# A change to a kernel

A Trainium2 kernel in raw Bass for eight cores. Each change is traced through the code before it is run; then its result is given, and at the end why.

## The inputs

From the reference program:

~~~python
D_MODEL = 1024
BATCH = 16
SEQ = 2048
DEPTH = 1
CTX_LEN = 256
GRID_W = 64
D_FOURIER = 512
N_FOURIER_GROUPS = 4
FOURIER_GROUP = D_FOURIER // N_FOURIER_GROUPS
D_RET = 512
N_RET_HEADS = 4
RET_HEAD_DIM = D_RET // N_RET_HEADS
D_MIX = D_FOURIER + D_RET
IN_SPLITS = (D_FOURIER, 2 * D_FOURIER, 2 * D_FOURIER + D_RET,
             2 * D_FOURIER + 2 * D_RET, 2 * D_FOURIER + 3 * D_RET)
D_IN = 2 * D_FOURIER + 4 * D_RET
RET_CHUNK = 128
ROPE_BASE = 10000.0
QK_SCALE = RET_HEAD_DIM ** -0.5
EPS = 1e-6
def setup_inputs(seed: int = 0) -> dict:
    key = jax.random.key(seed)
    ks = jax.random.split(key, 16)
    n = jax.random.normal
    base_gamma = 1.0 - 2.0 ** (-5.0 - np.arange(N_RET_HEADS, dtype=np.float32))
    base_logit = jnp.asarray(np.log(base_gamma / (1.0 - base_gamma)), jnp.float32)
    return {
        "x": n(ks[0], (BATCH, SEQ, D_MODEL), jnp.float32),
        "c": n(ks[1], (BATCH, D_MODEL), jnp.float32),
        "ctx": n(ks[2], (BATCH, CTX_LEN, D_MODEL), jnp.float32),
        "c_ctx": n(ks[3], (D_MODEL,), jnp.float32),
        "w_ada": n(ks[4], (DEPTH, D_MODEL, 3 * D_MODEL), jnp.float32) * (0.5 * D_MODEL ** -0.5),
        "b_ada": n(ks[5], (DEPTH, 3 * D_MODEL), jnp.float32) * 0.01,
        "g_pre": 1.0 + 0.02 * n(ks[6], (DEPTH, D_MODEL), jnp.float32),
        "g_post": 1.0 + 0.02 * n(ks[7], (DEPTH, D_MODEL), jnp.float32),
        "w_in": n(ks[8], (DEPTH, D_MODEL, D_IN), jnp.float32) * D_MODEL ** -0.5,
        "w_fourier": n(ks[9], (DEPTH, N_FOURIER_GROUPS, FOURIER_GROUP, FOURIER_GROUP), jnp.float32) * FOURIER_GROUP ** -0.5,
        "decay_logit": base_logit[None, None, :] + 0.05 * n(ks[10], (DEPTH, 2, N_RET_HEADS), jnp.float32),
        "ret_gn_gain": 1.0 + 0.02 * n(ks[11], (DEPTH, D_RET), jnp.float32),
        "w_out": n(ks[12], (DEPTH, D_MIX, D_MODEL), jnp.float32) * D_MIX ** -0.5,
    }
~~~

## The kernel

This version passes the check below. Parts that the changes do not touch are left out, as marked.

~~~python
import numpy as np
from contextlib import ExitStack
import concourse.bass as bass
import concourse.mybir as mybir
from concourse.bass_utils import run_bass_kernel_spmd
F32 = mybir.dt.float32
BF16 = mybir.dt.bfloat16
I32 = mybir.dt.int32
ALU = mybir.AluOpType
ACTF = mybir.ActivationFunctionType
N_CORES = 8
NB = 2
L = 2048
D = 1024
LC = 256
NT = L // 128
QK_SCALE = 128.0 ** -0.5
EPS = 1e-6
TOT = 205 * 1024
def host_consts():
    c = {}
    c["c_ident"] = np.eye(128, dtype=np.float32)
# ... lines 23 to 33 left out
    K = np.zeros((16, 4, 2, 2, 16, 4))
# ... lines 35 to 39 left out
    KE = np.zeros((16, 4, 2, 2, 16))
# ... lines 41 to 54 left out
    COS = np.concatenate([cosr, cosc], axis=1)
    SIN = np.concatenate([-sinr, -sinc, sinr, sinc], axis=1)
# ... lines 57 to 69 left out
    c["c_qn"] = np.tile(np.concatenate([m + 1, 128 - m])[None, :], (128, 1)).astype(np.float32)
    return c
def head_columns():
    d = np.arange(128).reshape(2, 2, 32).transpose(1, 0, 2).reshape(128)
    cols = [np.arange(1024)]
    for h in range(4):
        for i, order in ((0, d), (1, d), (2, np.arange(128)), (3, np.arange(128))):
            cols.append(1024 + 512 * i + 128 * h + order)
    return np.concatenate(cols)
CONST_SHAPES = {"c_ident": [128, 128], "c_R1": [128, 2048], "c_M": [128, 288], "c_CS": [128, 256],
                "c_cos": [128, 1024], "c_sin": [128, 2048], "c_pn": [128, 256], "c_idx": [128, 8],
                "c_qn": [128, 256]}
class Sems:
    def __init__(self, nc, stack, counted):
        self.nc, self.stack, self.counted = nc, stack, counted
        self.handle, self.total, self.value = {}, {}, {}
    def sem(self, name):
        if name not in self.handle:
            self.handle[name] = self.stack.enter_context(self.nc.semaphore("s_" + name))
            self.total[name] = 0
        return self.handle[name]
    def up(self, *event, by=1):
        h = self.sem(event[0])
        self.total[event[0]] += by
        assert event not in self.value, event
        self.value[event] = self.total[event[0]]
        return h
    def at(self, event):
        return 1 if self.counted is None else self.counted[event]
class Queue:
    def __init__(self, e, s):
        self.e, self.s, self.had = e, s, {}
    def wait_ge(self, *events):
        for event in events:
            if event is None:
                continue
            h, v = self.s.sem(event[0]), self.s.at(event)
            if self.had.get(event[0], 0) < v:
                self.had[event[0]] = v
                self.e.wait_ge(h, v)
class Banks:
    def __init__(self):
        self.freed_by = {}
    def take(self, k, *event):
        was = self.freed_by.get(k)
        self.freed_by[k] = event
        return was
class Ring:
    def __init__(self, *banks):
        self.banks, self.n = banks, 0
    def next(self):
        self.n += 1
        return self.banks[self.n % len(self.banks)]
class Mem:
    def __init__(self, nc, st):
        def din(name, shape):
            return nc.dram_tensor(name, shape, F32, kind="ExternalInput").ap()
# ... lines 127 to 140 left out
        self.out = nc.dram_tensor("out", [NB, L, D], F32, kind="ExternalOutput").ap()
        self.gg_scr = nc.dram_tensor("gg_scr", [NB, 128, D], F32).ap()
        R = st.enter_context(nc.sbuf_tensor("R", [128, TOT // 2], BF16))
        self.R, self.R32, self.RI = R, R.bitcast(F32), R.bitcast(I32)
        self.ps = [st.enter_context(nc.psum_tensor("ps%d" % i, [128, 512], F32)) for i in range(8)]
# ... lines 146 to 148 left out
        take = self.take
# ... lines 150 to 191 left out
        self.DT = v16(o_DT, 512).rearrange("p (h n) -> p h n", h=4)
        self.QD = v16(o_QD, 1024).rearrange("p (h s n) -> p h s n", h=4, s=2)
        self.qn = v32(o_qn, 256)
        self.R1 = v16(o_R1, 2048).rearrange("p (r c) -> p r c", r=16)
# ... lines 196 to 203 left out
        self.lg = v32(o_dl + 96, 8)
        self.gC = v32(o_dl + 128, 8)
        self.kq = v32(o_kq, 24)
        self.cT = v32(o_cT, 24)
# ... lines 208 to 213 left out
        self.shT = v32(o_shT, 24).rearrange("p (k r) -> p k r", k=8)
        self.S0 = [v32(o_S0 + b * 4096, 1024).rearrange("p (s h e) -> p s h e", s=2, h=4) for b in range(NB)]
        self.norm = {}
        for key, base, n_xt, tile in (("x0", P0, 8, 4), ("x1", P0 + 37504, 4, 4)):
# ... lines 218 to 231 left out
        self.X = [v16(take(1024), 512) for _ in range(4)]
# ... lines 233 to 242 left out
        self.S = v16(take(8192), 4096).rearrange("p (s c e) -> p s c e", s=2, c=16)
        self.PT = v16(take(4096), 2048).rearrange("p (c n) -> p c n", c=16)
        self.O = self.PT
        self.st = [[v32(take(512), 128) for _ in range(2)] for _ in range(2)]
        self.bn = v32(take(16 * 6 * 4), 96).rearrange("p (c s) -> p c s", c=16)
        self.rvar, self.rtA, self.rtB, self.rrs, self.mean, self.nb = [self.small(16) for _ in range(6)]
        assert self.off <= TOT, (self.off, TOT)
# ... lines 250 to 256 left out
    def take(self, nbytes):
        o = self.off
        self.off += (nbytes + 63) // 64 * 64
        return o
    def v16(self, o, n):
        return self.R[:, o // 2: o // 2 + n]
    def v32(self, o, n):
        return self.R32[:, o // 4: o // 4 + n]
    def vi(self, o, n):
        return self.RI[:, o // 4: o // 4 + n]
    def small(self, n):
        o = self.take(4 * n)
        return self.v32(o, n), self.vi(o, n)
    def norm_bufs(self, base, n_xt):
        self.off = base
        b = {"xt": [self.v32(self.take(4096), 1024) for _ in range(n_xt)]}
        b["xn"] = [self.v16(self.take(2048), 1024) for _ in range(2)]
        b["junk"] = [self.v16(self.take(2048), 1024) for _ in range(2)] if n_xt == 8 else b["xn"]
        b["ssq"] = [self.v32(self.take(16), 4) for _ in range(2)]
        b["var"], b["tA"], b["tB"] = [self.small(4) for _ in range(3)]
        b["rs"] = [self.v32(self.take(16), 4) for _ in range(2)]
        assert self.off <= TOT
        return b
    def W(self, ic, c0, c1):
        if c1 <= 1024:
            return self.WINF[:, ic, c0:c1]
        h = (c0 - 1024) // 512
        return self.WINR[h][:, ic, c0 - 1024 - 512 * h:c1 - 1024 - 512 * h]
def n_groups(key):
    return (4, 4) if key[0] == "x" else (1, 2)
def hT_bank(key, g):
    return 0 if key[0] == "c" else 4 * (g % 2)
def sp_program(q, s, M):
    dma = q.e.dma_start
    def norm_loads(key, src):
# ... lines 292 to 294 left out
        for g in range(n_g):
            for t in range(nt):
                slot = nt * (g % ring) + t
                if g >= ring:
                    q.wait_ge(("xn%d" % (t % 2), key, g - ring, t))
                elif key == "x1":
                    q.wait_ge(("OT", 0, 3, 0))
                elif key[0] == "c":
                    q.wait_ge(("xT", "x0", 3, 3))
                    if key == "c1":
# ... lines 305 to 311 left out
    def shuffles(b):
        for r in range(16):
            q.wait_ge(("X", b, r))
            dma(out=M.Xs[8 * r:8 * r + 8, :, :], in_=M.X[r % 4]).then_inc(s.up("shuf%d" % (r % 4), b, r, by=16), 16)
# ... lines 316 to 322 left out
    for b in range(NB):
        q.wait_ge(("gg", b, 1))
        dma(out=M.gg_scr[b], in_=M.ggt).then_inc(s.up("ggw", b, by=16), 16)
    for b in range(NB):
        dma(out=M.out[b], in_=M.x[b]).then_inc(s.up("xcopy%d" % b, b, by=16), 16)
        q.wait_ge(("ggw", b), ("OT", b, 3, 0))
        dma(out=M.GG, in_=M.gg_scr[b]).then_inc(s.up("ggr", b, by=16), 16)
        if b == 0:
            norm_loads("x1", M.x[1])
            shuffles(1)
    for b in range(NB):
        for t in range(NT):
            q.wait_ge(("oy%d" % (t % 8), b, t))
    q.wait_ge(("ggw", 1))
def pool_program(q, s, M):
    e, dma = q.e, q.e.dma_start
    for out, in_ in ((M.ident, M.cd["c_ident"]), (M.Mbf, M.cd["c_M"]), (M.CSbf, M.cd["c_CS"]),
                     (M.COS, M.cd["c_cos"].rearrange("p (t d) -> p t d", t=NT)),
                     (M.SIN, M.cd["c_sin"].rearrange("p (t d) -> p t d", t=NT)),
                     (M.wfbf, M.wf_d.rearrange("g c d -> c g d"))):
        dma(out=out, in_=in_).then_inc(s.up("const", s.total.get("const", 0), by=16), 16)
    wada_v = M.wada_d.rearrange("(k p) c -> p k c", p=128)
    win_v = M.win_d.rearrange("(k p) c -> p k c", p=128)
    for k in range(8):
        dma(out=M.WADA[:, k, :], in_=wada_v[:, k, 0:2048]).then_inc(s.up("wada", k, by=16), 16)
    def load_head(b, h):
        dma(out=M.WINR[h], in_=win_v[:, :, 1024 + 512 * h:1536 + 512 * h]).then_inc(s.up("winr%d" % h, b, by=16), 16)
    dma(out=M.WINF, in_=win_v[:, :, 0:1024]).then_inc(s.up("winf", by=16), 16)
    dma(out=M.R1, in_=M.cd["c_R1"].rearrange("p (r c) -> p r c", r=16)).then_inc(s.up("r1", by=16), 16)
    q.wait_ge(("x7", "x0", 3, 3))
    for h in range(4):
        load_head(0, h)
    for k in range(8):
        dma(out=M.WADG[:, k, :], in_=wada_v[:, k, 2048:3072]).then_inc(s.up("wadg", k, by=16), 16)
    for b in range(NB):
        def start(h):
            if (b, h) == (1, 0):
                q.wait_ge(("out", 0, 3, 0), ("G", 1, 3, 3), ("oy7", 0, 15), ("xT", "x1", 3, 3))
            elif h:
                q.wait_ge(("out", b, h - 1, 0))
            else:
                q.wait_ge(("S0", 1, 1), ("G", 0, 3, 3))
            q.wait_ge(("S0", b, 1))
            e.tensor_copy(out=M.S[:, 0, 0, :], in_=M.S0[b][:, 0, h, :])
            e.tensor_copy(out=M.S[:, 1, 15, :], in_=M.S0[b][:, 1, h, :]).then_inc(s.up("S0c", b, h), 1)
        def ST(h, sd, p):
            if sd == 0 and p == 0:
                start(h)
            for c, to in scan_steps(sd, p):
                q.wait_ge(("state%d" % sd, b, h, c))
                e.tensor_copy(out=M.S[:, sd, to, :], in_=M.st[sd][c % 2]).then_inc(s.up("cast%d" % sd, b, h, to), 1)
            if (h, sd, p) == (1, 1, 0):
                q.wait_ge(("rgate", b, 1, 3))
                dma(out=M.WOUT, in_=M.wout_d.rearrange("(k p) c -> p k c", p=128)).then_inc(s.up("wout", b, by=16), 16)
        retention_order(ST=ST)
        q.wait_ge(("xcopy%d" % b, b))
        for t in range(NT):
            q.wait_ge(("yn", b, t))
            dma(out=M.out[b, t * 128:(t + 1) * 128, :], in_=M.y[t % 8], accum_op=ALU.add).then_inc(
                s.up("oy%d" % (t % 8), b, t, by=16), 16)
        if b + 1 < NB:
            q.wait_ge(("oP", b, NT - 1, 1))
            for h in range(2):
                load_head(b + 1, h)
def pe_program(q, s, M):
    e, bank, ring = q.e, Banks(), Ring(2, 3)
    ps, psb, W = M.ps, M.psb, M.W
    def norm(key, hook=None):
        n_g, nt = n_groups(key)
        for g in range(n_g):
            bo = hT_bank(key, g)
            for k in range(4):
                q.wait_ge(bank.take(bo + k, "hT%d" % (k % 2), key, g, 2 * k + 1))
            if key == "x0" and g == 0:
                q.wait_ge(("const", 80))
            for t in range(nt):
                q.wait_ge(("xn%d" % (t % 2), key, g, t))
                xn = M.norm[key]["xn"][t % 2]
                for ic in range(8):
                    ins = e.transpose(out=psb[bo + ic // 2][:, (ic % 2) * 512 + t * 128:(ic % 2) * 512 + (t + 1) * 128],
                                      in_=xn[:, ic * 128:(ic + 1) * 128], identity=M.ident)
                ins.then_inc(s.up("xT", key, g, t), 1)
            if hook and g == 0:
                hook()
    def ada():
        q.wait_ge(("siluT",), ("wada", 7))
        q.wait_ge(bank.take(4, "ada"))
        for jc in range(16):
            for ic in range(8):
                ins = e.matmul(ps[4][:, jc * 3:jc * 3 + 3], M.WADA[:, ic, jc * 128:(jc + 1) * 128],
                               M.siluT[:, ic * 3:ic * 3 + 3], start=ic == 0, stop=ic == 7)
        ins.then_inc(s.up("adaP"), 1)
    def fourier(b):
        q.wait_ge(("winf",), ("r1",), ("hT0", "x%d" % b, 3, 5), ("hT1", "x%d" % b, 3, 7))
        def fproj(r):
            q.wait_ge(bank.take(r % 2, "U", b, r))
            for ic in range(8):
                ins = e.matmul(ps[r % 2][:, :], M.hT[:, ic, r:2048:16], W(ic, 0, 512), start=ic == 0, stop=ic == 7)
            ins.then_inc(s.up("fproj", b, r), 1)
        def st1(r):
            q.wait_ge(("U", b, r))
            q.wait_ge(bank.take(2 + r % 2, "X", b, r))
            e.matmul(ps[2 + r % 2][:, :], M.R1[:, r, :], M.U[r % 2], start=True, stop=True).then_inc(
                s.up("st1", b, r), 1)
        def fgate(k):
            g, tg, pg = k // 4, k % 4, 4 + k % 2
            q.wait_ge(bank.take(pg, "sf", b, k))
            for ic in range(8):
                ins = e.matmul(ps[pg][:, :], W(ic, 512 + g * 128, 512 + (g + 1) * 128),
                               M.hT[:, ic, tg * 512:(tg + 1) * 512], start=ic == 0, stop=ic == 7)
            ins.then_inc(s.up("fgate", b, k), 1)
        def E():
            q.wait_ge(bank.take(0, "YE", b))
            for g in range(4):
                ins = e.matmul(ps[0][:, g * 32:(g + 1) * 32], M.Xs[:, 0, g * 128:(g + 1) * 128], M.Mbf[:, 256:288],
                               start=True, stop=True)
            ins.then_inc(s.up("Ep", b), 1)
        def S2(g):
            for kq in range(4):
                q.wait_ge(bank.take(4 + kq, "Y", b, g, kq))
                for kk in range(4):
                    c0 = 0 if kq or kk else 128
                    ins = e.matmul(ps[4 + kq][:, kk * 128:(kk + 1) * 128],
                                   M.Xs[:, kq * 4 + kk, g * 128:(g + 1) * 128], M.Mbf[:, c0:c0 + 128],
                                   start=True, stop=True)
                ins.then_inc(s.up("S2", b, g, kq), 1)
        def G(g):
            q.wait_ge(("Y", b, g, 3), ("YE", b))
            for lp in range(4):
                q.wait_ge(bank.take(lp, "G", b, g, lp))
                q0, mir = 8 * (lp % 2), lp // 2
                e.matmul(ps[lp][:, :], M.ABm[:, g, 0, :], M.Yt[g][:, 0, q0:q0 + 8, mir:mir + 64],
                         start=True, stop=False)
                e.matmul(ps[lp][:, :], M.ABm[:, g, 1 + mir, :], M.Yt[g][:, 1, q0:q0 + 8, mir:mir + 64],
                         start=False, stop=True).then_inc(s.up("Gp", b, g, lp), 1)
# ... lines 458 to 477 left out
    def context(b):
        norm("c%d" % b)
        q.wait_ge(("winr0", 0), ("winr1", 0), ("winr2", 0), ("winr3", 0), ("hT0", "c%d" % b, 0, 5), ("hT1", "c%d" % b, 0, 7))
        for t in range(2):
            kb, vb = 4 + 2 * t, 5 + 2 * t
            q.wait_ge(bank.take(kb, "ckb", b, t), bank.take(vb, "cv", b, t))
            for h in range(4):
                for i, bk in ((1, kb), (2, vb)):
# ... lines 486 to 491 left out
        for sd in range(2):
            q.wait_ge(bank.take(sd, "S0", b, sd))
            kk = M.ckf if sd == 0 else M.ckb
            for h in range(4):
                for t in range(2):
                    ins = e.matmul(ps[sd][:, h * 128:(h + 1) * 128], kk[t][:, h * 128:(h + 1) * 128],
                                   M.cv[t][:, h * 128:(h + 1) * 128], start=t == 0, stop=t == 1)
            ins.then_inc(s.up("S0p", b, sd), 1)
    def gate():
        q.wait_ge(("wadg", 7), ("srep", 1))
        for b in range(NB):
            for half in range(2):
                bk = 1 + b * 2 + half
                q.wait_ge(bank.take(bk, "gg", b, half))
                for ic in range(8):
                    ins = e.matmul(ps[bk][:, :], M.srep[:, ic, b, :], M.WADG[:, ic, half * 512:half * 512 + 512],
                                   start=ic == 0, stop=ic == 7)
                ins.then_inc(s.up("ggp", b, half), 1)
    def retention(b):
        def P(h, t):
            q.wait_ge(("winr%d" % h, b if h < 2 else 0))
            q.wait_ge(bank.take(t % 2, "qkv", b, h, t))
            for ic in range(8):
                ins = e.matmul(ps[t % 2][:, 0:384], M.hT[:, ic, t * 128:(t + 1) * 128],
                               W(ic, 1024 + h * 512, 1408 + h * 512), start=ic == 0, stop=ic == 7)
            ins.then_inc(s.up("proj", b, h, t), 1)
        def RG(h, tg):
            q.wait_ge(bank.take(tg % 2, "sg", b, h, tg))
            for ic in range(8):
                ins = e.matmul(ps[tg % 2][:, :], W(ic, 1408 + h * 512, 1536 + h * 512),
                               M.hT[:, ic, tg * 512:(tg + 1) * 512], start=ic == 0, stop=ic == 7)
            ins.then_inc(s.up("rgate", b, h, tg), 1)
        def X(h, p):
            q.wait_ge(("rot", b, h, p))
            k = ring.next()
            q.wait_ge(bank.take(k, "XT", b, h, p))
            for a in range(2):
                for c in range(4):
                    ins = e.transpose(out=psb[k][:, (a * 4 + c) * 128:(a * 4 + c + 1) * 128],
                                      in_=M.qkv[h % 2][:, 4 * p + c, a * 128:(a + 1) * 128], identity=M.ident)
            ins.then_inc(s.up("Xp", b, h, p), 1)
        def KV(h, sd, p):
            q.wait_ge(("KFB", b, h, p))
            k = ring.next()
            steps = scan_steps(sd, p)
            q.wait_ge(bank.take(k, "state%d" % sd, b, h, steps[-1][0]))
            for c, _ in steps:
                ins = e.matmul(ps[k][:, c % 4 * 128:(c % 4 + 1) * 128], M.qkv[h % 2][:, c, sd * 128:(sd + 1) * 128],
                               M.qkv[h % 2][:, c, 256:384], start=True, stop=True)
            ins.then_inc(s.up("KV%d" % sd, b, h, p), 1)
        def SC(h, p):
            q.wait_ge(("XT", b, h, p))
            k = ring.next()
            q.wait_ge(bank.take(k, "PT", b, h, p))
            for c in range(4):
                ins = e.matmul(ps[k][:, c * 128:(c + 1) * 128], M.QKT[:, p, 1, c, :], M.QKT[:, p, 0, c, :],
                               start=True, stop=True)
            ins.then_inc(s.up("score", b, h, p), 1)
        def O(h, p):
            q.wait_ge(("PT", b, h, p), ("QD", b, h, p), ("S0c", b, h))
            q.wait_ge(bank.take(4 + p, "On", b, h, p))
            for c in range(4 * p + 3, 4 * p - 1, -1):
                q.wait_ge(("cast0", b, h, c) if c else None, ("cast1", b, h, c) if c < 15 else None)
                o = ps[4 + p][:, c % 4 * 128:(c % 4 + 1) * 128]
                e.matmul(o, M.PT[:, c, :], M.qkv[h % 2][:, c, 256:384], start=True, stop=False)
                e.matmul(o, M.QFB[:, p, 0, c % 4, :], M.S[:, 0, c, :], start=False, stop=False)
                e.matmul(o, M.QFB[:, p, 1, c % 4, :], M.S[:, 1, c, :], start=False, stop=True).then_inc(
                    s.up("out", b, h, c), 1)
        def OTp(h, p):
            q.wait_ge(("On", b, h, p))
            k = ring.next()
            q.wait_ge(bank.take(k, "OT", b, h, p))
            for c in range(4):
                ins = e.transpose(out=psb[k][:, c * 128:(c + 1) * 128], in_=M.O[:, 4 * p + c, :], identity=M.ident)
            ins.then_inc(s.up("OTp", b, h, p), 1)
        retention_order(P=P, RG=RG, X=X, KV=KV, SC=SC, O=O, OTp=OTp)
    def out(b):
        q.wait_ge(("wout", b), ("OT", b, 3, 0))
        for t in range(NT):
            for half in range(2):
                k = (t % 4) * 2 + half
                q.wait_ge(bank.take(k, "osq", b, t, half))
                for kc in range(8):
                    ins = e.matmul(ps[k][:, :], M.mixT[:, kc, t * 128:(t + 1) * 128],
                                   M.WOUT[:, kc, half * 512:(half + 1) * 512], start=kc == 0, stop=kc == 7)
                ins.then_inc(s.up("oP", b, t, half), 1)
    q.wait_ge(("const", 80))
    for g in range(4):
        for sc in range(2):
            c0 = (g % 2) * 256 + sc * 128
            ins = e.matmul(ps[5 + g // 2][:, c0:c0 + 128], M.CSbf[:, sc * 128:(sc + 1) * 128], M.wfbf[:, g, :],
                           start=True, stop=True)
    ins.then_inc(s.up("ABp"), 1)
    bank.take(5, "AB", 1)
    bank.take(6, "AB", 3)
    norm("x0", hook=ada)
    for b in range(NB):
        fourier(b)
        if b == 0:
            for bb in range(NB):
                context(bb)
            gate()
        retention(b)
        out(b)
        if b + 1 < NB:
            norm("x%d" % (b + 1))
def scan_steps(sd, p):
    if sd == 0:
        return [(c, c + 1) for c in range(4 * p, 4 * p + 4) if c < 15]
    return [(c, c - 1) for c in range(4 * p + 3, 4 * p - 1, -1) if c > 0]
EARLY = {6: [("R", 0)], 8: [("X", 0)], 10: [("QD", 0), ("R", 1), ("KV", 0, 0)], 11: [("ST", 0, 0)], 12: [("X", 1)],
         13: [("QD", 1), ("R", 2), ("KV", 0, 1)], 14: [("SC", 0), ("ST", 0, 1)], 15: [("X", 2), ("PT", 0)],
         16: [("QD", 2), ("KV", 0, 2)], 17: [("R", 3), ("SC", 1), ("ST", 0, 2)], 18: [("PT", 1), ("SC", 2)],
         19: [("X", 3), ("PT", 2)]}
LATE = {0: [("QD", 3), ("KV", 1, 3), ("KV", 0, 3)], 1: [("ST", 1, 3), ("SC", 3), ("ST", 0, 3)],
        2: [("KV", 1, 2), ("PT", 3)], 3: [("ST", 1, 2), ("KV", 1, 1), ("O", 3)],
        4: [("ST", 1, 1), ("BN", 3), ("KV", 1, 0), ("O", 2)], 5: [("ST", 1, 0), ("BN", 2)], 6: [("O", 1)],
        7: [("BN", 1), ("O", 0)], 8: [("BN", 0)], 9: [("T",)], 10: [("N", 3)],
        11: [("N", 2), ("OTp", 3)], 12: [("N", 1), ("OT", 3), ("OTp", 2)], 13: [("N", 0), ("OT", 2), ("OTp", 1)],
        14: [("OT", 1), ("OTp", 0)], 15: [("OT", 0)]}
def retention_order(**parts):
    def do(name, *args):
        if name in parts:
            parts[name](*args)
    for n in range(5):
        for i in range(20):
            if n < 4 and i < 16:
                do("P", n, i)
            elif n < 3 and i >= 16:
                do("RG", n, i - 16)
            elif n == 4 and i % 2 == 0 and i < 8:
                do("RG", 3, i // 2)
            if n:
                for part in LATE.get(i, ()):
                    do(part[0], n - 1, *part[1:])
            if n < 4:
                for part in EARLY.get(i, ()):
                    do(part[0], n, *part[1:])
def act_program(q, s, M):
    e = q.e
    ring = Ring(2, 3)
    ps, psb = M.ps, M.psb
    def act(out, in_, func, **kw):
        return e.activation(out=out, in_=in_, func=func, **kw)
    def norm(key, hook=None):
        n_g, nt = n_groups(key)
        bufs, row = M.norm[key], (int(key[1]) if key[0] == "x" else 2)
        ring = len(bufs["xt"]) // nt
        dst = M.hT if key[0] == "x" else M.hTc
        def squares(g):
            if ring == 1 and g:
                q.wait_ge(("xT", key, g - 1, nt - 1))
            elif key == "c1":
                q.wait_ge(("xT", "c0", 0, 1))
            for t in range(nt):
                slot = nt * (g % ring) + t
                q.wait_ge(("x%d" % slot, key, g, t))
                if g * nt + t >= 2:
                    q.wait_ge(("ssq", key, g * nt + t - 2))
                act(bufs["junk"][t % 2], bufs["xt"][slot], ACTF.Square,
                    accum_out=bufs["ssq"][g % 2][:, t:t + 1]).then_inc(s.up("ssq", key, g * nt + t), 1)
        def scale(g):
            q.wait_ge(("rs", key, g))
            for t in range(0, nt, 2):
                before = (g, t - 2) if t else (g - 1, nt - 2) if g else None
                if before:
                    q.wait_ge(("xT", key, *before))
                act(bufs["xn"][0], bufs["xt"][nt * (g % ring) + t], ACTF.Copy,
                    scale=bufs["rs"][g % 2][:, t:t + 1]).then_inc(s.up("xn0", key, g, t), 1)
        def evict(g):
            bo = hT_bank(key, g)
            q.wait_ge(("xT", key, g, nt - 1), ("aff",))
            for ic in (0, 1, 4, 5):
                src = psb[bo + ic // 2][:, (ic % 2) * 512:(ic % 2) * 512 + nt * 128]
                act(dst[:, ic, g * nt * 128:(g + 1) * nt * 128], src, ACTF.Identity, scale=M.aT[:, ic, row:row + 1],
                    bias=M.shT[:, ic, row:row + 1]).then_inc(s.up("hT0", key, g, ic), 1)
        if ring == 2:
            squares(0)
            for g in range(n_g):
                scale(g)
                if g + 1 < n_g:
                    squares(g + 1)
                if g == 0 and hook:
                    hook()
                evict(g)
        else:
            for g in range(n_g):
                squares(g)
                scale(g)
                evict(g)
    def ada():
        act(M.siluT, M.cT, ACTF.Silu).then_inc(s.up("siluT"), 1)
    def fourier(b):
        def sf(k):
            q.wait_ge(("fgate", b, k))
            act(M.mixT[:, k // 4, k % 4 * 512:(k % 4 + 1) * 512], ps[4 + k % 2][:, :],
                ACTF.Silu).then_inc(s.up("sf", b, k), 1)
# ... lines 689 to 701 left out
        for g in range(4):
            act(M.Yt[g][:, :, :, 64], ps[0][:, g * 32:(g + 1) * 32].rearrange("p (s q) -> p s q", s=2),
                ACTF.Copy).then_inc(s.up("YE", b) if g == 3 else s.up("YE_", b, g), 1)
        for g in range(4):
            for kq in range(4):
# ... lines 707 to 711 left out
    def context(b):
        norm("c%d" % b)
        for t in range(2):
            q.wait_ge(("ckv", b, t))
            if b:
                q.wait_ge(("S0p", 0, 1))
            q.wait_ge(("G", 0, 3, 3))
            act(M.cv[t], ps[5 + 2 * t][:, :], ACTF.Copy).then_inc(s.up("cv", b, t), 1)
        for sd in range(2):
            q.wait_ge(("S0p", b, sd))
            act(M.S0[b][:, sd, :, :], ps[sd].rearrange("p (h e) -> p h e", h=4), ACTF.Copy).then_inc(
                s.up("S0", b, sd), 1)
    def retention(b):
        def P(h, t):
            if t == 0:
                if h >= 2:
                    q.wait_ge(("out", b, h - 2, 0))
                elif h == 0:
                    q.wait_ge(("G", b, 3, 3))
                    if b == 0:
                        q.wait_ge(("ggp", 1, 1), ("S0p", 1, 1))
            q.wait_ge(("proj", b, h, t))
            act(M.qkv[h % 2][:, t, :], ps[t % 2][:, 0:384], ACTF.Copy).then_inc(s.up("qkv", b, h, t), 1)
        def RG(h, tg):
            q.wait_ge(("rgate", b, h, tg))
            act(M.mixT[:, 4 + h, tg * 512:(tg + 1) * 512], ps[tg % 2][:, :], ACTF.Silu).then_inc(
                s.up("sg", b, h, tg), 1)
        def X(h, p):
            q.wait_ge(("Xp", b, h, p))
            if h:
                q.wait_ge(("score", b, h - 1, p), ("QD", b, h - 1, p))
            elif b == 0 and p == 0:
                q.wait_ge(("ggw", 1))
            k = ring.next()
# ... lines 746 to 751 left out
        def N(h, p):
            q.wait_ge(("nb", b, h))
            for c in range(4 * p, 4 * p + 4):
                ins = act(M.O[:, c, :], ps[4 + p][:, c % 4 * 128:(c % 4 + 1) * 128], ACTF.Identity,
                          scale=M.rrs[0][:, c:c + 1], bias=M.nb[0][:, c:c + 1])
            ins.then_inc(s.up("On", b, h, p), 1)
        def used(*_):
            ring.next()
        retention_order(P=P, RG=RG, X=X, N=N, KV=used, SC=used, OTp=used)
    def out(b):
        for t in range(NT):
            y = M.y[t % 8]
            if t == 0:
                q.wait_ge(("OT", b, 3, 0), ("ggr", b))
            if t >= 8:
                q.wait_ge(("oy%d" % (t % 8), b, t - 8))
            if t >= 8 and t % 4 == 0:
                q.wait_ge(("ors", b, t // 4 - 2))
            for half in range(2):
# ... lines 771 to 778 left out
    act(M.e1, M.dl, ACTF.Exp, scale=-1.0).then_inc(s.up("e1"), 1)
    q.wait_ge(("e1",))
    act(M.spl, M.e1, ACTF.Ln, bias=1.0).then_inc(s.up("spl"), 1)
    q.wait_ge(("lg",))
    act(M.gC, M.lg, ACTF.Exp, scale=128.0)
    for h in range(4):
        for sd in range(2):
# ... lines 786 to 808 left out
def dve_program(q, s, M):
    e = q.e
    ring = Ring(2, 3)
    ps, psb = M.ps, M.psb
    step = [0]
    def tt(out, in0, in1, op):
        return e.tensor_tensor(out=out, in0=in0, in1=in1, op=op)
    def ts(out, in0, s1, s2, op0, op1=None):
        if op1 is None:
            return e.tensor_scalar(out=out, in0=in0, scalar1=s1, scalar2=None, op0=op0)
        return e.tensor_scalar(out=out, in0=in0, scalar1=s1, scalar2=s2, op0=op0, op1=op1)
    def stt(out, in0, sc, in1, op0, op1):
        return e.scalar_tensor_tensor(out=out, in0=in0, scalar=sc, in1=in1, op0=op0, op1=op1)
    def chain(ins):
        step[0] += 1
        ins.then_inc(s.up("chain", step[0]), 1)
        q.wait_ge(("chain", step[0]))
    def rsqrt(var, out, tA, tB):
        v, vi = var
        a, ai = tA
        b = tB[0]
        chain(e.tensor_scalar(out=ai, in0=vi, scalar1=1, scalar2=None, op0=ALU.arith_shift_right))
        chain(e.tensor_scalar(out=ai, in0=ai, scalar1=-1, scalar2=1597463007, op0=ALU.mult, op1=ALU.add))
        for it in range(3):
            chain(tt(b, a, a, ALU.mult))
            chain(tt(b, b, v, ALU.mult))
            chain(ts(b, b, -0.5, 1.5, ALU.mult, ALU.add))
            if it < 2:
                chain(tt(a, a, b, ALU.mult))
        return tt(out, a, b, ALU.mult)
    def cut(t, n):
        return t[0][:, 0:n], t[1][:, 0:n]
    def norm(key, hook=None):
        n_g, nt = n_groups(key)
        bufs, row = M.norm[key], (int(key[1]) if key[0] == "x" else 2)
        ring = len(bufs["xt"]) // nt
        dst = M.hT if key[0] == "x" else M.hTc
        var, tA, tB = [cut(bufs[n], nt) for n in ("var", "tA", "tB")]
        def rstd(g):
            q.wait_ge(("ssq", key, g * nt + nt - 1))
            chain(ts(var[0], bufs["ssq"][g % 2][:, 0:nt], 1.0 / D, EPS, ALU.mult, ALU.add))
            rsqrt(var, bufs["rs"][g % 2][:, 0:nt], tA, tB).then_inc(s.up("rs", key, g), 1)
        def scale(g):
            q.wait_ge(("rs", key, g))
            for t in range(1, nt, 2):
                before = (g, t - 2) if t > 1 else (g - 1, nt - 1) if g else None
                if before:
                    q.wait_ge(("xT", key, *before))
                ts(bufs["xn"][1], bufs["xt"][nt * (g % ring) + t], bufs["rs"][g % 2][:, t:t + 1], None,
                   ALU.mult).then_inc(s.up("xn1", key, g, t), 1)
        def evict(g):
            bo = hT_bank(key, g)
            q.wait_ge(("xT", key, g, nt - 1), ("aff",))
            for ic in (2, 3, 6, 7):
                src = psb[bo + ic // 2][:, (ic % 2) * 512:(ic % 2) * 512 + nt * 128]
                ts(dst[:, ic, g * nt * 128:(g + 1) * nt * 128], src, M.aT[:, ic, row:row + 1],
                   M.shT[:, ic, row:row + 1], ALU.mult, ALU.add).then_inc(s.up("hT1", key, g, ic), 1)
        if ring == 2:
            rstd(0)
            for g in range(n_g):
                scale(g)
                if g + 1 < n_g:
                    rstd(g + 1)
                if g == 0 and hook:
                    hook()
                evict(g)
        else:
            for g in range(n_g):
                rstd(g)
                scale(g)
                evict(g)
    def ada():
        q.wait_ge(("adaP",))
        chain(e.tensor_copy(out=M.adaT, in_=ps[4][:, 0:48]))
        ada3 = M.adaT.rearrange("p (j r) -> p j r", j=16)
        tt(M.shT, ada3[:, 0:8, :], M.bT[:, 0:8].unsqueeze(2).to_broadcast([128, 8, 3]), ALU.add).then_inc(
            s.up("ada"), 1)
        chain(tt(M.aT, ada3[:, 8:16, :], M.bT[:, 8:16].unsqueeze(2).to_broadcast([128, 8, 3]), ALU.add))
        stt(M.aT, M.aT, 1.0, M.gpre.unsqueeze(2).to_broadcast([128, 8, 3]), ALU.add, ALU.mult).then_inc(
            s.up("aff"), 1)
    def fourier(b):
# ... lines 890 to 893 left out
            e.tensor_copy(out=M.U[r % 2], in_=ps[r % 2][:, :]).then_inc(s.up("U", b, r), 1)
        for g in range(4):
            toks = M.mixT[:, g, :].rearrange("p (q j) -> p q j", q=16)
            for lp in range(4):
                q.wait_ge(("Gp", b, g, lp), ("sf", b, g * 4 + 3))
                if lp < 2:
                    o = toks[:, 8 * lp:8 * lp + 8, 0:64]
                    z = ps[lp].rearrange("p (q j) -> p q j", q=8)
                else:
                    o = toks[:, 8 * (3 - lp):8 * (3 - lp) + 8, 64:128]
                    z = ps[lp].rearrange("p (q j) -> p q j", q=8)[:, ::-1, ::-1]
                tt(o, z, o, ALU.mult).then_inc(s.up("G", b, g, lp), 1)
    def context(b):
        norm("c%d" % b)
        for t in range(2):
            q.wait_ge(("ckv", b, t))
            if b:
                q.wait_ge(("S0p", 0, 1))
            kp = ps[4 + 2 * t].rearrange("p (h d) -> p h d", h=4)
            tf, tb = [M.kq[:, c0:c0 + 4].unsqueeze(2).to_broadcast([128, 4, 128])
                      for c0 in ((16, 4) if t == 0 else (0, 20))]
            tt(M.ckf[t].rearrange("p (h d) -> p h d", h=4), kp, tf, ALU.mult)
            tt(M.ckb[t].rearrange("p (h d) -> p h d", h=4), kp, tb, ALU.mult).then_inc(s.up("ckb", b, t), 1)
    def gate():
        sil3 = M.siluT.rearrange("p (k r) -> p k r", k=8)
        for b in range(NB):
            e.tensor_copy(out=M.srep[:, :, b, :], in_=sil3[:, :, b:b + 1].to_broadcast([128, 8, 128])).then_inc(
                s.up("srep", b), 1)
        q.wait_ge(("gvec", 1))
        for b in range(NB):
            for half in range(2):
                q.wait_ge(("ggp", b, half))
                if b:
                    q.wait_ge(("ggw", 0))
                c0 = half * 512
                chain(tt(M.ggt[:, c0:c0 + 512], ps[1 + b * 2 + half][:, :], M.bg_rep[:, c0:c0 + 512], ALU.add))
                tt(M.ggt[:, c0:c0 + 512], M.ggt[:, c0:c0 + 512], M.gp_rep[:, c0:c0 + 512], ALU.mult).then_inc(
                    s.up("gg", b, half), 1)
    def retention(b):
        def R(h, p):
            piece = M.qkv[h % 2][:, 4 * p:4 * p + 4, 0:256]
            cos, sin = M.COS[:, 4 * p:4 * p + 4, :], M.SIN[:, 4 * p:4 * p + 4, :]
            if (b, h, p) == (0, 0, 0):
                q.wait_ge(("ggw", 1))
            q.wait_ge(("qkv", b, h, 4 * p + 3))
            tt(M.t1.rearrange("p (t v d) -> p t v d", t=4, d=64), piece.rearrange("p t (v d) -> p t v d", d=64),
               cos.unsqueeze(2).to_broadcast([128, 4, 4, 64]), ALU.mult)
            for u in range(2):
                ins = tt(M.t2.rearrange("p (t a u d) -> p t a u d", t=4, a=2, u=2)[:, :, :, u, :],
                         piece.rearrange("p t (a u d) -> p t a u d", a=2, u=2)[:, :, :, 1 - u, :],
                         sin[:, :, u * 64:(u + 1) * 64].unsqueeze(2).to_broadcast([128, 4, 2, 64]), ALU.mult)
            chain(ins)
            tt(piece, M.t1.rearrange("p (t d) -> p t d", t=4), M.t2.rearrange("p (t d) -> p t d", t=4),
               ALU.add).then_inc(s.up("rot", b, h, p), 1)
        def QD(h, p):
            q.wait_ge(("XT", b, h, p))
            if h:
                q.wait_ge(("out", b, h - 1, 4 * p))
            tt(M.QFB[:, p, :, :, :].rearrange("p s c n -> p s (c n)"),
               M.QKT[:, p, 0:1, :, :].rearrange("p a c n -> p a (c n)").to_broadcast([128, 2, 512]),
               M.QD[:, h, :, :].unsqueeze(2).to_broadcast([128, 2, 4, 128]), ALU.mult).then_inc(
                   s.up("QD", b, h, p), 1)
        def ST(h, sd, p):
            q.wait_ge(("KV%d" % sd, b, h, p))
            for c, to in scan_steps(sd, p):
                first = c == (15 if sd else 0)
                k = banks["KV", h, sd, p]
                if first:
                    was = M.S0[b][:, sd, h, :]
                    q.wait_ge(("S0", b, sd))
                else:
                    was = M.st[sd][1 - c % 2]
                    q.wait_ge(("state%d" % sd, b, h, c + (1 if sd else -1)))
                if 2 <= (15 - c if sd else c):
                    q.wait_ge(("cast%d" % sd, b, h, to + (2 if sd else -2)))
                elif h:
                    q.wait_ge(("cast%d" % sd, b, h - 1, 0 if sd else 15))
                stt(M.st[sd][c % 2], was, M.gC[:, 4 * sd + h:4 * sd + h + 1], ps[k][:, c % 4 * 128:(c % 4 + 1) * 128],
                    ALU.mult, ALU.add).then_inc(s.up("state%d" % sd, b, h, c), 1)
        def PT(h, p):
            q.wait_ge(("score", b, h, p))
            if h:
                q.wait_ge(("OTp", b, h - 1, p))
            tt(M.PT[:, 4 * p:4 * p + 4, :], ps[banks["SC", h, p]].rearrange("p (c n) -> p c n", c=4),
               M.DT[:, h:h + 1, :].to_broadcast([128, 4, 128]), ALU.mult).then_inc(s.up("PT", b, h, p), 1)
        def BN(h, p):
            q.wait_ge(("out", b, h, 4 * p))
            for c in range(4 * p + 3, 4 * p - 1, -1):
                e.bn_stats(out=M.bn[:, c, :], in_=ps[4 + p][:, c % 4 * 128:(c % 4 + 1) * 128]).then_inc(
                    s.up("bn", b, h, c), 1)
        def T(h):
            m, tA, tB, var, rs, nb = M.mean[0], M.rtA[0], M.rtB[0], M.rvar[0], M.rrs[0], M.nb[0]
            bn = M.bn
            q.wait_ge(("bn", b, h, 0))
            if h:
                q.wait_ge(("On", b, h - 1, 0))
            tt(m, bn[:, :, 1], bn[:, :, 4], ALU.add)
            chain(tt(tA, bn[:, :, 1], bn[:, :, 4], ALU.subtract))
            tt(tA, tA, tA, ALU.mult)
            chain(tt(tB, bn[:, :, 2], bn[:, :, 5], ALU.add))
            chain(ts(tB, tB, 1.0 / 128, EPS, ALU.mult, ALU.add))
            chain(stt(var, tA, 0.25, tB, ALU.mult, ALU.add))
            ts(m, m, 0.5, None, ALU.mult)
            chain(rsqrt(M.rvar, rs, M.rtA, M.rtB))
            stt(nb, m, -1.0, rs, ALU.mult, ALU.mult).then_inc(s.up("nb", b, h), 1)
        def OT(h, p):
            q.wait_ge(("OTp", b, h, p), ("sg", b, h, p))
            o = M.mixT[:, 4 + h, p * 512:(p + 1) * 512]
            stt(o, psb[banks["OTp", h, p]][:, 0:512], M.gn[:, h:h + 1], o, ALU.mult, ALU.mult).then_inc(
                s.up("OT", b, h, p), 1)
        banks = {}
        def bank_of(name):
            def note(*key):
                banks[(name, *key)] = ring.next()
            return note
        retention_order(R=R, X=bank_of("X"), QD=QD, KV=bank_of("KV"), ST=ST, SC=bank_of("SC"), PT=PT, BN=BN, T=T,
                        OTp=bank_of("OTp"), OT=OT)
    def out(b):
        q.wait_ge(("ggr", b))
        for g in range(4):
            ss2 = M.oss[g % 2].rearrange("p (t h) -> p t h", h=2)
            q.wait_ge(("osq", b, g * 4 + 3, 1))
            chain(tt(M.ovar[0], ss2[:, :, 0], ss2[:, :, 1], ALU.add))
            chain(ts(M.ovar[0], M.ovar[0], 1.0 / D, EPS, ALU.mult, ALU.add))
            rsqrt(M.ovar, M.ors[g % 2][0], M.otA, M.otB).then_inc(s.up("ors", b, g), 1)
            q.wait_ge(("ors", b, g))
            for t in range(4):
                y = M.y[(g * 4 + t) % 8]
                stt(y, y, M.ors[g % 2][0][:, t:t + 1], M.GG, ALU.mult, ALU.mult).then_inc(
                    s.up("yn", b, g * 4 + t), 1)
    q.wait_ge(("spl",))
    ts(M.lg, M.spl, -1.0, None, ALU.mult).then_inc(s.up("lg"), 1)
    q.wait_ge(("lg",))
    for h in range(4):
        chain(ts(M.tmpD[h], M.pn[:, 0:128], M.lg[:, h:h + 1], None, ALU.mult))
        stt(M.tmpD[h], M.pn[:, 128:256], M.lg[:, 4 + h:5 + h], M.tmpD[h], ALU.mult, ALU.add).then_inc(
            s.up("tmpD", h), 1)
    q.wait_ge(("kq",))
    ts(M.QD, M.tmpQ, QK_SCALE, None, ALU.mult)
    for h in range(4):
        q.wait_ge(("expD", h))
# ... lines 1035 to 1046 left out
def emit(counted):
    nc = bass.Bass("TRN2", target_bir_lowering=False)
    st = ExitStack()
    M = Mem(nc, st)
    s = Sems(nc, st, counted)
    with nc.Block() as block:
        @block.tensor
        def _(eng):
            pe_program(Queue(eng, s), s, M)
        @block.scalar
        def _(eng):
            act_program(Queue(eng, s), s, M)
        @block.vector
        def _(eng):
            dve_program(Queue(eng, s), s, M)
        @block.gpsimd
        def _(eng):
            pool_program(Queue(eng, s), s, M)
        @block.sync
        def _(eng):
            sp_program(Queue(eng, s), s, M)
    st.close()
    return nc, s.value
def build_program():
    return emit(emit(None)[1])[0]
_CACHE = {}
# ... lines 1073 to 1102 left out
~~~

## The check

Each version is built for the chip and then run in the instruction-level simulator with its race detector on. The run must end, and the outputs must be finite and agree with the reference within bounds. A version can fail by a data race, a semaphore race, a deadlock, NaN or inf, wrong values, a read of memory that it has not written, or a refusal by the build. The simulator fills memory that was never written with NaN and refuses most reads of bytes that still belong to an earlier tile. The race detector takes semaphore waits and drains, with what follows from them, as order. Queue order serves between TensorE's matmuls and transposes, except in the row-tile case below; on another engine it does not order a compute instruction's write after an earlier compute instruction's read, whatever the distance. It also counts as data races, when nothing orders them, two engines on one PSUM bank and 32-partition quadrant, reads included; two matmuls from different row tiles of one tiling mode into one bank and quadrant; and two Pool instructions in which different Q7 cores both read or both write the same 16 partitions, the cores being counted from each operand's start partition. A wait on an engine's compute instruction covers its earlier compute instructions. Most reads of SBUF or PSUM bytes last written under another tensor's name are refused, padding included.

## Change 1, to the kernel above

~~~diff
--- before.py
+++ after.py
@@ -365,13 +365,15 @@
             q.wait_ge(("S0", b, 1))
             e.tensor_copy(out=M.S[:, 0, 0, :], in_=M.S0[b][:, 0, h, :])
             e.tensor_copy(out=M.S[:, 1, 15, :], in_=M.S0[b][:, 1, h, :]).then_inc(s.up("S0c", b, h), 1)
-        def ST(h, sd, p):
-            if sd == 0 and p == 0:
+        def ST(h, n):
+            if n == 0:
                 start(h)
-            for c, to in scan_steps(sd, p):
-                q.wait_ge(("state%d" % sd, b, h, c))
-                e.tensor_copy(out=M.S[:, sd, to, :], in_=M.st[sd][c % 2]).then_inc(s.up("cast%d" % sd, b, h, to), 1)
-            if (h, sd, p) == (1, 1, 0):
+            for step in range(4 * n, min(4 * n + 4, 15)):
+                for sd, to in ((0, step + 1), (1, 14 - step)):
+                    q.wait_ge(("state%d" % sd, b, h, step))
+                    e.tensor_copy(out=M.S[:, sd, to, :], in_=M.st[sd][step % 2]).then_inc(
+                        s.up("cast%d" % sd, b, h, to), 1)
+            if (h, n) == (1, 3):
                 q.wait_ge(("rgate", b, 1, 3))
                 dma(out=M.WOUT, in_=M.wout_d.rearrange("(k p) c -> p k c", p=128)).then_inc(s.up("wout", b, by=16), 16)
         retention_order(ST=ST)
@@ -534,7 +536,7 @@
             q.wait_ge(("KFB", b, h, p))
             k = ring.next()
             steps = scan_steps(sd, p)
-            q.wait_ge(bank.take(k, "state%d" % sd, b, h, steps[-1][0]))
+            q.wait_ge(bank.take(k, "state%d" % sd, b, h, 15 - steps[-1][0] if sd else steps[-1][0]))
             for c, _ in steps:
                 ins = e.matmul(ps[k][:, c % 4 * 128:(c % 4 + 1) * 128], M.qkv[h % 2][:, c, sd * 128:(sd + 1) * 128],
                                M.qkv[h % 2][:, c, 256:384], start=True, stop=True)
@@ -599,16 +601,14 @@
     if sd == 0:
         return [(c, c + 1) for c in range(4 * p, 4 * p + 4) if c < 15]
     return [(c, c - 1) for c in range(4 * p + 3, 4 * p - 1, -1) if c > 0]
-EARLY = {6: [("R", 0)], 8: [("X", 0)], 10: [("QD", 0), ("R", 1), ("KV", 0, 0)], 11: [("ST", 0, 0)], 12: [("X", 1)],
-         13: [("QD", 1), ("R", 2), ("KV", 0, 1)], 14: [("SC", 0), ("ST", 0, 1)], 15: [("X", 2), ("PT", 0)],
-         16: [("QD", 2), ("KV", 0, 2)], 17: [("R", 3), ("SC", 1), ("ST", 0, 2)], 18: [("PT", 1), ("SC", 2)],
-         19: [("X", 3), ("PT", 2)]}
-LATE = {0: [("QD", 3), ("KV", 1, 3), ("KV", 0, 3)], 1: [("ST", 1, 3), ("SC", 3), ("ST", 0, 3)],
-        2: [("KV", 1, 2), ("PT", 3)], 3: [("ST", 1, 2), ("KV", 1, 1), ("O", 3)],
-        4: [("ST", 1, 1), ("BN", 3), ("KV", 1, 0), ("O", 2)], 5: [("ST", 1, 0), ("BN", 2)], 6: [("O", 1)],
-        7: [("BN", 1), ("O", 0)], 8: [("BN", 0)], 9: [("T",)], 10: [("N", 3)],
-        11: [("N", 2), ("OTp", 3)], 12: [("N", 1), ("OT", 3), ("OTp", 2)], 13: [("N", 0), ("OT", 2), ("OTp", 1)],
-        14: [("OT", 1), ("OTp", 0)], 15: [("OT", 0)]}
+EARLY = {5: [("R", 0)], 7: [("X", 0)], 9: [("R", 1)], 10: [("QD", 0)], 11: [("X", 1)], 12: [("QD", 1)],
+         13: [("R", 2), ("SC", 0)], 14: [("PT", 0)], 15: [("X", 2), ("SC", 1)], 16: [("QD", 2), ("PT", 1)],
+         17: [("R", 3)], 18: [("SC", 2)], 19: [("X", 3), ("PT", 2)]}
+LATE = {0: [("QD", 3), ("KV", 0, 0), ("KV", 1, 3)], 1: [("ST", 0), ("SC", 3)], 2: [("KV", 0, 1), ("KV", 1, 2), ("PT", 3)],
+        3: [("ST", 1)], 4: [("KV", 0, 2), ("KV", 1, 1)], 5: [("ST", 2)], 6: [("KV", 0, 3), ("KV", 1, 0), ("O", 2)],
+        7: [("ST", 3), ("BN", 2), ("O", 1)], 8: [("BN", 1), ("O", 3)], 9: [("O", 0), ("BN", 3)], 10: [("BN", 0)],
+        11: [("T",)], 12: [("N", 3)], 13: [("N", 2), ("OTp", 3)], 14: [("N", 1), ("OT", 3), ("OTp", 2)],
+        15: [("N", 0), ("OT", 2), ("OTp", 1)], 16: [("OT", 1), ("OTp", 0)], 17: [("OT", 0)]}
 def retention_order(**parts):
     def do(name, *args):
         if name in parts:
@@ -936,6 +936,8 @@
             if (b, h, p) == (0, 0, 0):
                 q.wait_ge(("ggw", 1))
             q.wait_ge(("qkv", b, h, 4 * p + 3))
+            if p or h:
+                q.wait_ge(("rot", b, h, p - 1) if p else ("rot", b, h - 1, 3))
             tt(M.t1.rearrange("p (t v d) -> p t v d", t=4, d=64), piece.rearrange("p t (v d) -> p t v d", d=64),
                cos.unsqueeze(2).to_broadcast([128, 4, 4, 64]), ALU.mult)
             for u in range(2):
@@ -953,23 +955,25 @@
                M.QKT[:, p, 0:1, :, :].rearrange("p a c n -> p a (c n)").to_broadcast([128, 2, 512]),
                M.QD[:, h, :, :].unsqueeze(2).to_broadcast([128, 2, 4, 128]), ALU.mult).then_inc(
                    s.up("QD", b, h, p), 1)
-        def ST(h, sd, p):
-            q.wait_ge(("KV%d" % sd, b, h, p))
-            for c, to in scan_steps(sd, p):
-                first = c == (15 if sd else 0)
-                k = banks["KV", h, sd, p]
-                if first:
-                    was = M.S0[b][:, sd, h, :]
-                    q.wait_ge(("S0", b, sd))
-                else:
-                    was = M.st[sd][1 - c % 2]
-                    q.wait_ge(("state%d" % sd, b, h, c + (1 if sd else -1)))
-                if 2 <= (15 - c if sd else c):
-                    q.wait_ge(("cast%d" % sd, b, h, to + (2 if sd else -2)))
-                elif h:
-                    q.wait_ge(("cast%d" % sd, b, h - 1, 0 if sd else 15))
-                stt(M.st[sd][c % 2], was, M.gC[:, 4 * sd + h:4 * sd + h + 1], ps[k][:, c % 4 * 128:(c % 4 + 1) * 128],
-                    ALU.mult, ALU.add).then_inc(s.up("state%d" % sd, b, h, c), 1)
+        def ST(h, n):
+            q.wait_ge(("KV0", b, h, n), ("KV1", b, h, 3 - n))
+            for step in range(4 * n, min(4 * n + 4, 15)):
+                for sd, c in ((0, step), (1, 15 - step)):
+                    to = c - 1 if sd else c + 1
+                    k = banks["KV", h, sd, 3 - n if sd else n]
+                    if step == 0:
+                        was = M.S0[b][:, sd, h, :]
+                        q.wait_ge(("S0", b, sd))
+                    else:
+                        was = M.st[sd][1 - step % 2]
+                        q.wait_ge(("state%d" % sd, b, h, step - 1))
+                    if step >= 2:
+                        q.wait_ge(("cast%d" % sd, b, h, to + (2 if sd else -2)))
+                    elif h:
+                        q.wait_ge(("cast%d" % sd, b, h - 1, 0 if sd else 15))
+                    stt(M.st[sd][step % 2], was, M.gC[:, 4 * sd + h:4 * sd + h + 1],
+                        ps[k][:, c % 4 * 128:(c % 4 + 1) * 128], ALU.mult, ALU.add).then_inc(
+                            s.up("state%d" % sd, b, h, step), 1)
         def PT(h, p):
             q.wait_ge(("score", b, h, p))
             if h:
~~~

### Trace

**Step 1. The hunks in order.**
- Pool `ST(h, n)`: interleaves the two scan directions by step. It writes `M.S[:, 0, step+1]` and `M.S[:, 1, 14-step]`, waits `state0/1` by step, and issues the WOUT DMA at `(1, 3)`.
- PE `KV`: the bank's release event is now named by step, `15 - steps[-1][0]` for sd 1.
- `EARLY`/`LATE`: new tables. Backward and forward KV are paired and late, O runs 2, 1, 3, 0, and SC and PT of the early head move, as do the T/N/OTp/OT parts.
- DVE `R`: a new wait on the previous `rot`.
- DVE `ST(h, n)`: both directions interleaved; `M.st[sd][step % 2]`; `state` events by step.

**Step 2. Do the step numbers and events agree across engines?**
For sd 1, `scan_steps(1, p)` with p = 3-n gives c = 15-4n downward, so step = 15-c runs 4n, 4n+1, and so on; p = 0 ends at c = 1, step 14. KV(0,3) also ends at c = 14, step 14. The release events are `state` steps 3, 7, 11 and 14, and DVE emits steps 0..14 for both directions. Every name that is waited for exists.

Slot reuse: step s writes `st[sd][s%2]`, last written at s-2. The wait is on cast `to-2` = s-1 for sd 0, which is the `to` of step s-2. For sd 1, `to+2` = 16-s = 14-(s-2). At s = 2 these are cast0 to 1 and cast1 to 14, both made at step 0. Step s also overwrites the slot read as `was` by step s-1; `q.wait_ge(("state%d" % sd, b, h, step - 1))` orders that. For h > 0, step 0 waits for cast 15 and cast 0, the casts of step 14. These agree.

**Step 3. Does the new O order break the waits on "last" events?**
O runs p = 2, 1, 3, 0, so c = 0 is still the last `out`. The Pool wait `("out", b, h - 1, 0)` and the ACT wait `("out", b, h - 2, 0)` still cover every O matmul. BN runs 2, 1, 3, 0, so `("bn", b, h, 0)` is last as well. O(2) at i=6 needs cast0 up to 11 (step 10) and cast1 down to 8 (step 6); both come from ST(2) at i=5. O(1) needs cast1 to 4, which is step 10. O(3) and O(0), at i=8 and 9, need step 14, from ST(3) at i=7. Nothing is out of order here.

**Step 4. R's scratch.**
`t1` and `t2` are rewritten by R while the previous `rot` instruction read them. The new wait names that instruction: p-1 of the same head, or p = 3 of the head before. At (0,0) of a batch no wait is added, and none is needed for the first batch. For b = 1, `("qkv", 1, 0, 3)` follows ACT and PE work that itself follows batch 0's rotations. Closed.

**Step 5. Ring of banks 2 and 3, iteration n = 0.**
Allocations, naming alternate banks u and v: X0 u, X1 v, SC0 u (after XT0), X2 v (XT1), SC1 u (PT0), SC2 v (XT2), X3 u (PT1). DVE's PT0 is at i=14 and PT1 at i=16. With h = 0, PT has no OTp wait. KV00 in the next iteration takes v and waits for PT2, issued at i=19; KV13 takes u and waits for XT3. Iteration 0 moves forward.

PE, ACT and DVE all call `next()` in the same order, through `X`, `KV`, `SC`, `OTp` and `used`, so their bank numbers agree.

**Step 6. Iteration n = 1, late head 0, early head 1.**
From i=0, with bank a for KV00:
- i=0: KV00 a, KV13 b.
- i=1: SC3 a, after state0 step 3.
- i=2: KV01 b after state1 step 3; KV12 a after PT(0,3). DVE issues PT(0,3) at i=2, after ST(0), and needs only `score`.
- i=4: KV02 b, KV11 a, after step 7.
- i=6: KV03 b, KV10 a, after step 11.
- i=7: X(1,0) b, after state0 step 14.
- i=11: X(1,1) a, after state1 step 14.
- i=13: LATE first: OTp(0,3) b after XT(1,0); then EARLY SC(1,0) a after XT(1,1).
- i=14: OTp(0,2) b, after OT(0,3).
- i=15: OTp(0,1) a. Its bank's last holder is SC(1,0), so the wait is `("PT", b, 1, 0)`.
- i=16: OTp(0,0).

Each of PE's waits up to i=14, KV12's for PT(0,3) apart, has its producer already placed ahead of it: N(0,3) on ACT at i=12, and OT(0,3) on DVE in LATE at i=14, before the EARLY part.

**Step 7. Can PT(1,0) complete before OTp(0,1)?**
DVE reaches `("PT", 0)` in EARLY at i=14. Its body has `if h: q.wait_ge(("OTp", b, h - 1, p))`, here `("OTp", 0, 0, 0)`. The wait protects `M.PT[:, 0:4]`, which is `M.O`, until the transposes of head 0 have read it.

On PE the OTp order is 3, 2, 1, 0, so this event is value 4 of semaphore OTp. OTp(0,0) is at i=16, behind OTp(0,1) at i=15.

OTp(0,1) stands behind `bank.take(k, "OT", ...)`, which returned `("PT", 0, 1, 0)`. PT events so far: four of head 0, the last at i=2 of this iteration, then PT(1,0) as value 5. Only DVE raises this semaphore, and no later PT can pass the stalled one, because the wait stands in DVE's own program.

So PE waits for PT = 5 while OTp has reached 2, and DVE waits for OTp = 4 while PT stands at 4. `Queue.had` removes neither wait: the values 5 and 4 have not been waited for before.

**Step 8. Does the parity hold, so that OTp(0,1) really takes SC(1,0)'s bank?**
Between SC(1,0) and OTp(0,1) the only allocation is OTp(0,2): at i=14 LATE holds one PE ring part and EARLY holds only PT. Two banks alternate, so OTp(0,1) is two places after SC(1,0) and shares its bank. The absolute bank number is immaterial.

In the old tables OTp(h-1,0) stood in LATE at i=14, ahead of SC(0) in EARLY at i=14, with PT(0) at 15; the new tables invert this.

**Step 9. Remaining places.**
`M.S[:, 0, 0]` and `M.S[:, 1, 15]` are written after the previous head's `out` at c = 0. KV of head h precedes O(h,0) on PE, so reuse of `qkv[h%2]` stays covered by `out`. QD(h,0) at i=10 follows O(h-1,0) at i=9. WOUT still waits for `("rgate", b, 1, 3)`. The left-out ACT body of X is not needed for the cycle.

**Step 10. Forecast.**
No race or illegal operand was found in the printed lines before iteration 1. The cycle between PE at `OTp(0,1)` and DVE at `PT(1,0)` is fixed by program order and semaphore counts, so every schedule in batch 0 should meet it. The run is expected to stop with PE and DVE waiting on each other, the other engines stalling behind them.

Verdict before the run: it deadlocks (chance of passing: 3 in 100).

### Result

The version deadlocked.

~~~text
DeadlockException: Deadlock detected!
simulate(): machine quiescent with 5 timeline(s) still parked — deadlock:
  Core 0: DVE waits for PE, PE waits for DVE.
  Core 0: DVE is stuck at I-7308 (EventSemaphore, just before kernel.py:815): s_OTp (Sem163) is 2 and must be >= 4. PE I-1701 (Matmult, kernel.py:567) would add 1, but comes 4 instructions after I-1697, where PE is stuck; 29 more instructions would add to it.
  Core 0: PE is stuck at I-1697 (EventSemaphore, just before kernel.py:567): s_PT (Sem149) is 4 and must be >= 5. DVE I-7309 (TensorTensor, kernel.py:815) would add 1, but comes 1 instruction after I-7308, where DVE is stuck; 27 more instructions would add to it.
  Core 0: PL is stuck at I-9371 (EventSemaphore, just before kernel.py:374): s_state0 (Sem155) is 15 and must be >= 16. DVE I-7331 (TensorScalarPtr, kernel.py:821) would add 1, but comes 23 instructions after I-7308, where DVE is stuck; 104 more instructions would add to it.
  Core 0: ACT is stuck at I-5697 (EventSemaphore, just before kernel.py:635): s_Xp (Sem146) is 6 and must be >= 7. PE I-1711 (Matmult, kernel.py:532) would add 1, but comes 14 instructions after I-1697, where PE is stuck; 25 more instructions would add to it.
  Core 0: SP is stuck at I-9968 (EventSemaphore, just before kernel.py:329): s_OT (Sem164) is 1 and must be >= 16. DVE I-7310 (TensorScalarPtr, kernel.py:821) would add 1, but comes 2 instructions after I-7308, where DVE is stuck; 30 more instructions would add to it.
~~~

## Trying a fix

Step 7 found it: s_PT 4 of 5 is `OTp(0,1)` on PE, s_OTp 2 of 4 is `PT(1,0)` on DVE. The new `EARLY` entry 13 sets it off. A repair must place `("SC", 0)` after `("OTp", 0)`; moving early scores leaves the paired scan untouched.

~~~diff
--- before.py
+++ after.py
@@ -603,6 +603,6 @@
     return [(c, c - 1) for c in range(4 * p + 3, 4 * p - 1, -1) if c > 0]
 EARLY = {5: [("R", 0)], 7: [("X", 0)], 9: [("R", 1)], 10: [("QD", 0)], 11: [("X", 1)], 12: [("QD", 1)],
-         13: [("R", 2), ("SC", 0)], 14: [("PT", 0)], 15: [("X", 2), ("SC", 1)], 16: [("QD", 2), ("PT", 1)],
-         17: [("R", 3)], 18: [("SC", 2)], 19: [("X", 3), ("PT", 2)]}
+         13: [("R", 2)], 15: [("X", 2)], 16: [("QD", 2), ("SC", 0)], 17: [("R", 3), ("SC", 1), ("PT", 0)],
+         18: [("PT", 1), ("SC", 2)], 19: [("X", 3), ("PT", 2)]}
 LATE = {0: [("QD", 3), ("KV", 0, 0), ("KV", 1, 3)], 1: [("ST", 0), ("SC", 3)], 2: [("KV", 0, 1), ("KV", 1, 2), ("PT", 3)],
         3: [("ST", 1)], 4: [("KV", 0, 2), ("KV", 1, 1)], 5: [("ST", 2)], 6: [("KV", 0, 3), ("KV", 1, 0), ("O", 2)],
~~~

All four `OTp` now precede `SC(h,0)`. From index 13 the banks go OTp3 b, OTp2 a, OTp1 b, X2 a, OTp0 b, SC0 a, SC1 b, SC2 a, X3 b. Their release waits are XT0, XT1, OT3, OT2, OT1, XT2, OT0, PT0 and PT1, each placed earlier. Iteration 0 and the head-3 tail also advance. The remaining risk is a race in the paired scan or in left-out lines that the deadlock hid; this seems small. Chance of passing: 87 in 100.

The patched version passed the check.

The run confirms that the cycle is gone and that the paired scan passes in the simulator; the patched version was not run on a chip. The patch cures the fault. It keeps every part of change 1 and gives up only the early placing of `SC` 0 and 1, with the `PT` parts that read them, among the transposes. "A repair must place" `("SC", 0)` after `("OTp", 0)` is too strong: directly ahead of `OTp(0,0)`, on the other bank, it would also break this cycle.

## Why change 1 failed

Each engine runs its program in order and stops at an unmet wait, so the next allocation of `SC(h,0)`'s bank must neither be `OTp(h-1,0)` itself nor stand ahead of it on PE: `PT(h,0)`, which frees that bank, waits for that transpose. The rule comes from code and message. Before change 1, `OTp(h-1,0)` stood in LATE at i=14, ahead of `SC(0)` in EARLY at i=14. A chip would hang too; the Trainium skill's page on debugging hangs lists unsatisfiable semaphore waits as a cause.

The trace in hindsight. The forecast was right, and by the real cause. Steps 6, 7 and 8 decided it.

Step 3 is false in "both come from ST(2)" for O(2)'s casts. `cast0` to 11 is step 10, in ST(2), but `cast1` to 8 is step 6, in ST(1), whose steps are 4 to 7. The conclusion is untouched, since ST(1) is at i=3.

The deadlock showed that the first iteration runs through and said nothing about the order beyond the stall. The pass of the patched version fills that in: with the scores moved, the paired scans, the O order 2, 1, 3, 0 and the new `rot` wait met no fault in the check. No deciding step rested on left-out lines; step 9 names the unseen ACT body and does not use it.

To carry over. When a schedule table moves parts that share a rotating set of PSUM banks, replay the bank sequence across adjacent iterations and list, for each allocation, the release event it inherits. Check that the producer of that event does not itself wait for this allocation or for one placed after it on the same queue.
